# A change to a kernel

A Trainium2 kernel in Tile for eight cores. Each change is traced through the code before it is run; then its result is given, and at the end why.

## The inputs

From the reference program:

~~~python
D_MODEL = 1024
BATCH = 1
SEQ = 256
DEPTH = 2
N_META = 16
N_EVEN = (DEPTH + 1) // 2
N_ODD = DEPTH // 2
EPS = 1e-6
CONV_CH = D_MODEL // 2
CONV_WIDTH = 31
SB_HEADS = 8
SB_HEAD_DIM = 64
SB_WIDTH = SB_HEADS * SB_HEAD_DIM
Q_BLOCK = 128
EVEN_IN = 2 * CONV_CH + 3 * SB_WIDTH
EVEN_MIX = CONV_CH + SB_WIDTH
LRU_WIDTH = 1408
LRU_BLOCKS = 16
LRU_BLOCK_DIM = LRU_WIDTH // LRU_BLOCKS
LRU_CONV_WIDTH = 4
LRU_C = 8.0
D_FF = 2688
N_EXPERTS = 8
TOP_K = 2
D_FF_EXPERT = 3584
kernel_name = 'hybrid_conv_stickbreak_rglru_moe'
~~~

The reference program's inputs, by name, type and shape, before any split over the cores:

~~~text
x: bfloat16 [1, 256, 1024]
meta_tokens: bfloat16 [16, 1024]
mix_norm_even: bfloat16 [1, 1024]
w_in_even: bfloat16 [1, 1024, 2560]
conv_w: bfloat16 [1, 31, 512]
conv_b: bfloat16 [1, 512]
conv_ln_g: bfloat16 [1, 512]
conv_ln_b: bfloat16 [1, 512]
q_norm_g: bfloat16 [1, 64]
k_norm_g: bfloat16 [1, 64]
w_out_even: bfloat16 [1, 1024, 1024]
ffn_norm_even: bfloat16 [1, 1024]
ffn_w_gate: bfloat16 [1, 1024, 2688]
ffn_w_up: bfloat16 [1, 1024, 2688]
ffn_w_down: bfloat16 [1, 2688, 1024]
mix_norm_odd: bfloat16 [1, 1024]
w_in_odd: bfloat16 [1, 1024, 2816]
lru_conv_w: bfloat16 [1, 4, 1408]
lru_conv_b: bfloat16 [1, 1408]
gate_r_w: bfloat16 [1, 16, 88, 88]
gate_r_b: bfloat16 [1, 1408]
gate_i_w: bfloat16 [1, 16, 88, 88]
gate_i_b: bfloat16 [1, 1408]
lru_lambda: bfloat16 [1, 1408]
w_out_odd: bfloat16 [1, 1408, 1024]
ffn_norm_odd: bfloat16 [1, 1024]
router_w: bfloat16 [1, 1024, 8]
moe_w_gate: bfloat16 [1, 8, 1024, 3584]
moe_w_up: bfloat16 [1, 8, 1024, 3584]
moe_w_down: bfloat16 [1, 8, 3584, 1024]
~~~

## The kernel

This version passes the check below. Parts that the changes do not touch are left out, as marked.

~~~python
import numpy as np
import ml_dtypes
import concourse.bass as bass
from concourse import mybir
AF = mybir.ActivationFunctionType
ALU = mybir.AluOpType
BF = mybir.dt.bfloat16
F32 = mybir.dt.float32
I32 = mybir.dt.int32
U16 = mybir.dt.uint16
FH = mybir.dt.float16
EPS = 1e-6
GROUPS = [list(range(8))]
ALL = ("core_a", "core_b", "hbm")
PAIRS = ("core_a", "core_b")
LNEXP = "natural_log_exp_and_others"
T = 272
NT = 34
CAP = 256
NF = 14
TP = 36
TT = 8 * TP
# ... lines 23 to 36 left out
        "w_out_odd": (None, ALL, None),
        "moe_w_gate": (None, PAIRS, None, "hbm"),
        "moe_w_up": (None, PAIRS, None, "hbm"),
        "moe_w_down": (None, PAIRS, "hbm", None),
    }
def _constants():
    p = np.arange(128)[:, None]
    q = np.arange(128)[None]
    cols = {}
    cols["bd64"] = np.where(p // 64 == q // 64, 1.0 / 64, 0.0)
    c = np.arange(432)[None]
    base = np.where(c < 272, 0, np.where(c < 416, 272, 416))
    cols["mask"] = np.where(p >= c - base, -30000.0, 0.0)
    cols["nu"] = np.where(p >= q, -1.0, 0.0)
    cols["id2"] = (p % 64 == np.arange(64)[None]).astype(np.float32)
    cols["iota"] = np.broadcast_to(np.arange(1, CAP + 1)[None], (128, CAP)).astype(np.float32)
    j = np.arange(3)[None] * 12 + p % 12
    cols["valid"] = ((j < NT) & ~((p < 12) & (j < 16))).astype(np.float32)
    cols["us"] = (p < q).astype(np.float32)
    off, arrays, o = {}, [], 0
    for k, v in cols.items():
        off[k] = (o, v.shape[1])
        o += v.shape[1]
        arrays.append(v)
    return off, np.concatenate(arrays, axis=1).astype(ml_dtypes.bfloat16), np.eye(128).astype(ml_dtypes.bfloat16)
def kernel(tc, ins, outs):
    nc = tc.nc
    sy, ac, ve, po, pe = nc.sync, nc.scalar, nc.vector, nc.gpsimd, nc.tensor
    out = outs[0]
    pid = nc.partition_id()
    pair2 = pid // 2 * 2
    SYNC = mybir.DependencyInfo(mybir.DependencyClass.Sync, mybir.DependencyReason.DATA)
# ... lines 69 to 71 left out
    def after(late, early):
        tc.add_manual_dep(late.ins, early.ins.name, SYNC, reason="pace")
    with (
        tc.sbuf_pool(name="cst", bufs=1) as cst,
        tc.sbuf_pool(name="big", bufs=1) as big,
        tc.psum_pool(name="ps", bufs=7) as psp,
        tc.psum_pool(name="pw", bufs=1) as pswarm,
        tc.manual_schedule(),
    ):
        def bank(dt=F32):
            return psp.tile([128, 512 if dt == F32 else 1024], dt, name="bank")
        MU, MD, R0 = 57344, 2 * 57344, 3 * 57344
        LAY = {
            "wo": MD, "xt": MD + 16384, "win": MD + 22528, "xT": MD + 27648,
            "fg": MD + 32768, "fu": MD + 38144, "fd": MD + 43520, "wio": MD + 22528,
            "dl": MD + 55296, "woo": 49152, "junk2": 53248, "rbs": 106496, "agn": 107584, "gg": 106496, "tr": 108672, "ti": 110848,
            "htall": MD + 16384, "Pm": MD, "PG": MD + 4096,
            "send3a": MU, "send3b": MU + 2880, "rv4a": MU + 4608, "rv4b": MU + 7488, "otok0": MU + 9216, "otok1": MU + 10496,
            "of0": MU + 11264, "of1": MU + 11712, "ytm": MU + 20480, "otalla": MU + 28672, "otallb": MU + 40960,
        }
        def lay(base, *items):
            for nm, size in items:
                LAY[nm] = base
                base += (size + 31) // 32 * 32
            return base
        lay(R0, ("junk", 2048), ("sq", 544), ("rq", 1088), ("qh", 1088), ("zc", 1728), ("sp", 864), ("ww", 864),
            ("upad", 608), ("mix", 544), ("vtok", 384), ("dw", 2048), ("sg", 1088), ("selw", 1056), ("sel", 204), ("dge", 544), ("dgh", 544), ("dgl", 544),
            ("mixr", 544), ("xown", 1088))
        lay(R0, ("xc", 1088), ("lsq", 544), ("lrs", 136))
        for i in ("1", "2", "3"):
            LAY["hg" + i], LAY["sqn" + i] = 55296, 56384
        for i in ("1", "2"):
            lay(R0, ("hall" + i, 4352), ("send" + i, 4352))
        lay(R0 + 8704, ("hid", 1632), ("sl0", 1088), ("sl1", 1088), ("sl2", 1088), ("recv2", 4352))
        lay(R0 + 8704, ("xpad", 1100), ("xcv", 1088), ("aa", 2176), ("e2", 2176), ("yl", 1088), ("recv3", 4352))
        lay(R0, ("htok", 2080), ("xcmp0", 4096), ("xcmp1", 4096), ("GT", 2304), ("sm0", 1024), ("sm1", 1024), ("yT0", 1024),
            ("yT1", 1024), ("yT2", 1024), ("yT3", 1024), ("hidm0", 2048))
        class Arena:
            def tile(self, shape, dt, name):
                if name in LAY:
                    return big.tile(shape, dt, name=name, offset=LAY[name])
                return cst.tile(shape, dt, name=name)
        act = wts = Arena()
        ident = cst.tile([128, 128], BF, name="ident")
        C = cst.tile([128, carr.shape[1]], BF, name="C")
        xt = act.tile([128, 3, 1024], BF, name="xt")
        win = wts.tile([128, 8, 320], BF, name="win")
        vecA = cst.tile([32, 128], BF, name="vecA")
        vecB = cst.tile([64, 128], BF, name="vecB")
        vTG = cst.tile([128, 8], F32, name="vTG")
        vTA = cst.tile([128, 32], F32, name="vTA")
        vTB = cst.tile([128, 64], F32, name="vTB")
        rw = cst.tile([128, 8, 8], BF, name="rw")
        rwf = cst.tile([128, 8, 8], F32, name="rwf")
        def cc(name, rows=128, lo=0, n=None):
            o, w = off[name]
            return C[0:rows, o + lo:o + (w if n is None else lo + n)]
        def idt(rows=128, n=128):
            return ident[0:rows, 0:n]
        vecG = cst.tile([8, 128], BF, name="vecG")
        wrm = cst.tile([128, 512], BF, name="wrm")
        EPSB = cst.tile([128, 1], F32, name="EPSB")
# ... lines 134 to 138 left out
        sy.dma_start(out=xt[16:128, 0, :], in_=ins["x"][0, 0:112, :])
        sy.dma_start(out=ident[:], in_=itab[:, :])
        ac.dma_start(out=xt[0:16, 0, :], in_=ins["meta_tokens"][:, :])
        ac.dma_start(out=xt[0:16, 2, :], in_=ins["x"][0, 240:256, :])
        ac.preload_act_table_set(LNEXP)
        po.dma_start(out=vecG[:], in_=ins["mix_norm_even"][0].rearrange("(r c) -> r c", c=128))
        wi = ins["w_in_even"]
        def load_win(eng, slot, base):
            eng.dma_start(
                out=win[:, :, slot * 64:(slot + 1) * 64],
                in_=wi[0, :, bass.ds(pid * 64 + base, 64)].rearrange("(k p) c -> p k c", p=128),
            )
        load_win(sy, 0, 1024)
# ... lines 152 to 155 left out
        load_win(sy, 4, 2048)
        po.dma_start(out=vecA[0:15, :], in_=ins["conv_w"][0, 0:30, :].rearrange("(i j) c -> i (j c)", j=2))
        po.dma_start(out=vecA[15:16, 0:64], in_=ins["conv_w"][0, 30:31, :])
        po.dma_start(out=vecA[16:17, 0:64], in_=ins["conv_b"][:, :])
        po.dma_start(out=vecA[17:18, 0:64], in_=ins["q_norm_g"][:, :])
        po.dma_start(out=vecA[18:19, 0:64], in_=ins["k_norm_g"][:, :])
        T_ = {}
        mgt, mut, mdt = [None] * 8, [None] * 8, [None] * 14
        def gu_off(e, fc):
            return e * 28672 + fc * 8192
        def simple(nm, shape, view, src):
            def go():
                if nm not in T_:
                    T_[nm] = wts.tile(shape, BF, name=nm)
                return view(T_[nm]), src
            return go
        def gu(e, fc, kh, t):
            def go():
                lst, nm, o = ((mgt, "moe_w_gate", 0), (mut, "moe_w_up", MU))[t]
                n = 512 if fc < 3 else 256
                c = e * 4 + fc
                if lst[c] is None:
                    lst[c] = big.tile([128, 8, n], BF, name=f"{nm}{c}", offset=o + gu_off(e, fc))
                k0, k1 = (0, 8) if fc == 3 else (kh * 4, kh * 4 + 4)
                src = ins[nm][0, e, k0 * 128:k1 * 128, fc * 512:fc * 512 + n]
                return lst[c][:, k0:k1, :], src.rearrange("(k p) f -> p k f", p=128)
            return go
        DS = ((4, 5), (6, 7), (1, 2), (3, 0))
        def down(e, j):
            def go():
                mdt[j * 2 + e] = big.tile([128, NF, 256], BF, name=f"md{j}{e}", offset=MD + DS[j][e] * 7168)
                return mdt[j * 2 + e][:], ins["moe_w_down"][0, e, :, j * 256:(j + 1) * 256].rearrange("(f p) n -> p f n", p=128)
            return go
# ... lines 189 to 196 left out
        loads.append(simple("fd", [112, 3, 1024], lambda t: t[:], ins["ffn_w_down"][0].rearrange("(k p) n -> p k n", p=112)))
        for h, base in ((1, 1408 - 80), (0, 0)):
            loads.append(simple("wio", [128, 8, 512], lambda t, h=h: t[:, :, h * 256:(h + 1) * 256],
                                wid[0, :, bass.ds(pid * 176 + base, 256)].rearrange("(k p) c -> p k c", p=128)))
        loads.append(lambda: (rw[:], ins["router_w"][0].rearrange("(k p) e -> p k e", p=128)))
        def gu_all(e, fc):
            return [gu(e, fc, kh, t) for kh in range(2 if fc < 3 else 1) for t in range(2)]
# ... lines 204 to 213 left out
        load_at = [0]
        def prefetch(n, dep):
            for i in range(n):
                if load_at[0] < len(loads):
                    o, src = loads[load_at[0]]()
                    load_at[0] += 1
                    d = sy.dma_start(out=o, in_=src)
                    if i == 0 and dep is not None:
                        after(d, dep)
        prefetch(5, None)
        def load_vec(eng, r, nm, w_, n):
            eng.dma_start(out=vecB[r:r + n, 0:w_], in_=ins[nm][0].rearrange("(r c) -> r c", c=w_))
# ... lines 226 to 230 left out
        def exchange(dst, src, then=0, dep=None, **pattern):
            with tc.collective(replica_groups=GROUPS, sems=1, shared_outs=[dst]) as col:
                (recv,) = col.sems
                inc = col.remote_dma_broadcast_einops(dst, src, remote_sem=recv, **pattern)
                if then:
                    prefetch(then, dep or col.last_trigger)
                col.wait_inc(recv, inc, acquire=[dst])
        def rsqrt_small(dst, src_ps, tmp):
            ac.activation(tmp, src_ps, AF.Ln, bias=EPSB[0:tmp.shape[0], :])
            ac.activation(dst, tmp, AF.Exp, scale=-0.5)
        wps_ = pswarm.tile([128, 512], F32, name="wps_")
        ones = cst.tile([128, 128], BF, name="ones")
        cd = cst.tile([128, 128], BF, name="cd")
        c512 = cst.tile([64, 64], BF, name="c512")
        nones = cst.tile([128, 128], BF, name="nones")
        def warm(n):
            for _ in range(n):
                pe.matmul(wps_[:], wrm[:, 0:128], wrm[:], start=True, stop=True, skip_group_check=True)
        warm(8)
        ssq = act.tile([128, 3], F32, name="ssq")
        rst = act.tile([128, 3], F32, name="rst")
        junk = act.tile([128, 1024], BF, name="junk")
        junk2 = act.tile([128, 1024], BF, name="junk2")
        upad = act.tile([128, 304], FH, name="upad")
        vtok = act.tile([128, 3, 64], FH, name="vtok")
        ems = act.tile([128, 3], F32, name="ems")
        dge = act.tile([128, T], BF, name="dge")
        dgh = act.tile([128, T], BF, name="dgh")
        dgl = act.tile([128, T], BF, name="dgl")
        selw = act.tile([128, 528], BF, name="selw")
        sel = act.tile([128, 3, NT], BF, name="sel")
        ve.memset(ssq[:], 1.0)
        ve.memset(ones[:], 1.0)
        ve.memset(cd[:], 1.0 / 1024)
        ve.memset(c512[:], 1.0 / 512)
        ve.memset(nones[:], -1.0)
        ve.memset(upad[:], 0.0)
        ve.memset(vtok[:], 0.0)
        ve.memset(selw[:], 0.0)
        xT = act.tile([128, 8, T], FH, name="xT")
        ac.activation(junk[:], xt[:, 0, :], AF.Square, accum_out=ssq[:, 0:1])
        ve.scalar_tensor_tensor(out=junk2[:], in0=xt[:, 1, :], scalar=1.0, in1=xt[:, 1, :], op0=ALU.mult, op1=ALU.mult, accum_out=ssq[:, 1:2])
        ac.activation(junk[0:16, :], xt[0:16, 2, :], AF.Square, accum_out=ssq[0:16, 2:3])
        KG = ((0, 1, 2), (3, 4, 7), (5, 6))
        tbk = [bank(BF) for _ in KG]
        where = {k: tbk[g][:, i * T:(i + 1) * T] for g, ks in enumerate(KG) for i, k in enumerate(ks)}
        for k in range(8):
            pe.transpose(where[k][:, 256:272], xt[0:16, 2, k * 128:(k + 1) * 128], idt(16, 16))
        vb = bank(BF)
        pe.transpose(vb[:, 0:8], vecG[:, :], idt(8, 8))
        ve.tensor_copy(out=vTG[:], in_=vb[:, 0:8])
        for ks in KG:
            for k in ks:
                pe.transpose(where[k][:, 0:128], xt[:, 0, k * 128:(k + 1) * 128], idt())
                pe.transpose(where[k][:, 128:256], xt[:, 1, k * 128:(k + 1) * 128], idt())
        for k in range(8):
            if k in KG[1]:
                ac.activation(xT[:, k, :], where[k], AF.Copy, scale=vTG[:, k:k + 1])
            else:
                ve.tensor_scalar(out=xT[:, k, :], in0=where[k], scalar1=vTG[:, k:k + 1], scalar2=None, op0=ALU.mult)
        ve.tensor_scalar(out=ems[:], in0=ssq[:], scalar1=EPS / 1024, scalar2=EPS * EPS, op0=ALU.mult, op1=ALU.add)
        CH = ((0, 0, 128), (1, 128, 128), (2, 256, 16))
        for i, o, n in CH:
            ve.tensor_scalar(out=dge[:, o:o + n], in0=ident[:, 0:n], scalar1=ems[:, i:i + 1], scalar2=None, op0=ALU.mult)
        G1, G2 = bank(), bank()
        KO = (0, 1, 3, 2, 5, 4, 6, 7)
        for j, k in enumerate(KO):
            pe.matmul(G1[:, 0:T], win[:, k, 0:128], xT[:, k, :], start=j == 0, stop=j == 7)
        mq = bank()
        def g2(lo, hi):
            for j in range(lo, hi):
                pe.matmul(G2[:, 0:T], win[:, KO[j], 128:256], xT[:, KO[j], :], start=j == 0, stop=j == 7)
        g2(0, 4)
        va = bank(BF)
        pe.transpose(va[:, 0:32], vecA[:, :], idt(32, 32))
        ve.tensor_copy(out=vTA[:], in_=va[:, 0:32])
        pe.matmul(mq[:, 0:T], ones[:], dge[:], start=True, stop=False)
        ac.activation(rst[:], ssq[:], AF.Ln, scale=1.0 / 1024, bias=EPSB[:])
        ac.activation(rst[:], rst[:], AF.Exp, scale=-0.5)
        sq = act.tile([128, T], BF, name="sq")
        ac.activation(sq[:], G1[:, 0:T], AF.Square)
        pe.matmul(mq[:, 0:T], cc("bd64"), sq[:], start=False, stop=True)
        g2(4, 8)
        gq8 = cst.tile([64, 1], F32, name="gq8")
        ve.tensor_scalar(out=gq8[:], in0=vTA[0:64, 17:18], scalar1=vTA[0:64, 18:19], scalar2=0.125, op0=ALU.mult, op1=ALU.mult)
        for i, o, n in CH:
            ve.tensor_scalar(out=dgh[:, o:o + n], in0=ident[:, 0:n], scalar1=rst[:, i:i + 1], scalar2=None, op0=ALU.mult)
        for i, o, n in CH:
            ve.scalar_tensor_tensor(out=dgl[:, o:o + n], in0=ident[:, 0:n], scalar=rst[:, i:i + 1], in1=dgh[:, o:o + n], op0=ALU.mult, op1=ALU.subtract)
        zz = bank()
        W = 432
        pe.matmul(zz[:, 0:W], idt(), cc("mask"), start=True, stop=False, skip_group_check=True)
        rb = bank()
        pe.matmul(rb[:, 0:T], ones[:], dgh[:], start=True, stop=False)
        pe.matmul(rb[:, 0:T], ones[:], dgl[:], start=False, stop=True)
        vps = bank()
        for i, (o, n) in enumerate(((0, 128), (128, 128), (256, 16))):
            for k in range(8):
                pe.matmul(vps[0:n, i * 64:(i + 1) * 64], xT[:, k, o:o + n], win[:, k, 256:320], start=k == 0, stop=k == 7)
        rq = act.tile([128, T], F32, name="rq")
        ac.activation(rq[:], mq[:, 0:T], AF.Ln)
        ac.activation(rq[:], rq[:], AF.Exp, scale=-0.5)
        po.tensor_copy(out=selw[:, 256:384], in_=ident[:])
        for i in range(3):
            po.tensor_copy(out=sel[:, i, :], in_=selw[:, bass.ds(pid * NT + 256 - 128 * i, NT)])
        load_vec(po, 40, "lru_conv_b", 88, 2)
        load_vec(po, 42, "gate_r_b", 88, 2)
        load_vec(po, 44, "gate_i_b", 88, 2)
        load_vec(po, 46, "lru_lambda", 88, 2)
        po.dma_start(out=vecB[48:56, 0:88], in_=ins["lru_conv_w"][0].rearrange("j (b c) -> (j b) c", c=88))
        dw = wts.tile([128, 16, 64], BF, name="dw")
        po.tensor_tensor(out=dw[:], in0=cc("id2").unsqueeze(1).to_broadcast([128, 16, 64]),
                         in1=vTA[:, 0:16].unsqueeze(2).to_broadcast([128, 16, 64]), op=ALU.mult)
        rbs = act.tile([128, T], F32, name="rbs")
        agn = act.tile([128, T], F32, name="agn")
        ac.copy(rbs[:], rb[:, 0:T])
        qh = act.tile([64, 2, T], FH, name="qh")
        ve.scalar_tensor_tensor(out=qh[:, 0, :], in0=G1[0:64, 0:T], scalar=gq8[:], in1=rq[0:64, :], op0=ALU.mult, op1=ALU.mult)
        ve.tensor_tensor(out=qh[:, 1, :], in0=G1[64:128, 0:T], in1=rq[64:128, :], op=ALU.mult)
        sg = act.tile([64, T], F32, name="sg")
        ve.tensor_tensor(out=agn[:], in0=G2[:, 0:T], in1=rbs[:], op=ALU.mult)
        ve.tensor_scalar(out=sg[:], in0=agn[64:128, :], scalar1=-40.0, scalar2=None, op0=ALU.max)
        ac.activation(sg[:], sg[:], AF.Exp, scale=-1.0)
        pe.matmul(zz[:, 0:272], qh[:, 1, 0:128], qh[:, 0, :], start=False, stop=False, skip_group_check=True)
        pe.matmul(zz[:, 272:416], qh[:, 1, 128:256], qh[:, 0, 128:272], start=False, stop=False, skip_group_check=True)
        pe.matmul(zz[0:16, 416:432], qh[:, 1, 256:272], qh[:, 0, 256:272], start=False, stop=True, skip_group_check=True)
        zc = act.tile([128, W], F32, name="zc")
        sp = act.tile([128, W], FH, name="sp")
        ve.tensor_scalar(out=zc[:], in0=zz[:, 0:W], scalar1=40.0, scalar2=None, op0=ALU.min)
        ac.activation(zc[:], zc[:], AF.Exp)
        ac.activation(sg[:], sg[:], AF.Ln, bias=1.0)
# ... lines 362 to 366 left out
        for i, n in ((0, 128), (1, 128), (2, 16)):
            for m in range(8):
                pe.matmul(xo[:, m * NT:(m + 1) * NT], xt[0:n, i, m * 128:(m + 1) * 128], sel[0:n, i, :], start=i == 0 and m == 0,
                          stop=i == 2, skip_group_check=True)
        ve.scalar_tensor_tensor(out=sp[:], in0=zz[:, 0:W], scalar=60000.0, in1=zc[:], op0=ALU.min, op1=ALU.max)
        ve.tensor_tensor(out=upad[0:64, 30:30 + T], in0=agn[0:64, :], in1=sg[:], op=ALU.mult)
        po.tensor_tensor(out=upad[64:128, 29:29 + T], in0=agn[0:64, :], in1=sg[:], op=ALU.mult)
        ve.tensor_scalar(out=vtok[0:16, 2, :], in0=vps[0:16, 128:192], scalar1=rst[0:16, 2:3], scalar2=None, op0=ALU.mult)
        warm(4)
        cps = bank()
        def conv(lo, hi):
            for i in range(lo, hi):
                pe.matmul(cps[0:64, 0:T], dw[:, i, :], upad[:, 2 * i:2 * i + T], start=i == 0, stop=i == 15)
        pe.matmul(zz[:, 0:272], cc("nu"), sp[:, 0:272], start=False, stop=False, skip_group_check=True)
        pe.matmul(zz[:, 128:272], nones[:], sp[:, 272:416], start=False, stop=False, skip_group_check=True)
        pe.matmul(zz[:, 256:272], nones[:], sp[:, 416:432], start=False, stop=False, skip_group_check=True)
        pe.matmul(zz[:, 272:416], cc("nu"), sp[:, 272:416], start=False, stop=False, skip_group_check=True)
        pe.matmul(zz[:, 400:416], nones[:], sp[:, 416:432], start=False, stop=False, skip_group_check=True)
        pe.matmul(zz[:, 416:432], cc("nu"), sp[:, 416:432], start=False, stop=True, skip_group_check=True)
        conv(0, 6)
        ww = act.tile([128, W], FH, name="ww")
        ac.activation(ww[:], zz[:, 0:W], AF.Exp)
        mix = act.tile([128, T], FH, name="mix")
        ops = bank()
        pe.matmul(ops[64:128, 0:T], vtok[:, 0, :], ww[:, 0:272], start=True, stop=False, skip_group_check=True)
        pe.matmul(ops[64:128, 128:272], vtok[:, 1, :], ww[:, 272:416], start=False, stop=False, skip_group_check=True)
        pe.matmul(ops[64:128, 256:272], vtok[:, 2, :], ww[:, 416:432], start=False, stop=True, skip_group_check=True)
        conv(6, 16)
        ac.copy(mix[64:128, :], ops[64:128, 0:T])
        bmix = ve.tensor_scalar(out=mix[0:64, :], in0=cps[0:64, 0:T], scalar1=vTA[0:64, 16:17], scalar2=None, op0=ALU.add)
        mixr = act.tile([128, 8, NT], FH, name="mixr")
        exchange(mixr[:], mix[:].rearrange("p (s t) -> p s t", t=NT), then=2, dep=bmix, rearrange="R p S t -> S p R t")
        warm(4)
        lm = bank()
        for r in range(8):
            pe.matmul(lm[0:64, 0:NT], c512[:], mixr[0:64, r, :], start=r == 0, stop=r == 7)
        vb = bank(BF)
        pe.transpose(vb[:, 0:64], vecB[:, :], idt(64, 64))
        warm(2)
        xc = act.tile([64, 8, NT], F32, name="xc")
        ve.tensor_tensor(out=xc[:], in0=mixr[0:64, :, :], in1=lm[0:64, 0:NT].unsqueeze(1).to_broadcast([64, 8, NT]), op=ALU.subtract)
        ve.tensor_copy(out=vTB[:], in_=vb[:, 0:64])
        wo = T_["wo"]
        lsq = act.tile([64, 8, NT], BF, name="lsq")
        ac.activation(lsq[:], xc[:], AF.Square)
        lam = cst.tile([88, 8], F32, name="lam")
        hb = cst.tile([88, 4], F32, name="hb")
        ve.tensor_scalar(out=lam[:, 0:2], in0=vTB[0:88, 46:48], scalar1=-1.0, scalar2=None, op0=ALU.mult)
        ve.tensor_scalar(out=lam[:, 2:4], in0=lam[:, 0:2], scalar1=40.0, scalar2=None, op0=ALU.min)
# ... lines 416 to 418 left out
        for r in range(8):
            pe.matmul(lv[0:64, 0:NT], c512[:], lsq[:, r, :], start=r == 0, stop=r == 7)
        warm(6)
        ve.tensor_tensor(out=xc[:], in0=xc[:], in1=vTB[0:64, 24:32].unsqueeze(2).to_broadcast([64, 8, NT]), op=ALU.mult)
        lrs = act.tile([64, NT], F32, name="lrs")
        rsqrt_small(lrs[:], lv[0:64, 0:NT], lrs[:])
        ac.preload_act_table_set("silu_and_others")
        b1 = ve.tensor_tensor(out=xc[:], in0=xc[:], in1=lrs[:].unsqueeze(1).to_broadcast([64, 8, NT]), op=ALU.mult)
        ve.tensor_tensor(out=xc[:], in0=xc[:], in1=vTB[0:64, 32:40].unsqueeze(2).to_broadcast([64, 8, NT]), op=ALU.add)
        prefetch(2, b1)
        ac.activation(mixr[0:64, :, :], xc[:], AF.Silu)
        ac.preload_act_table_set(LNEXP)
        xown = act.tile([128, 8, NT], F32, name="xown")
        ve.tensor_copy(out=xown[:], in_=xo[:, 0:T].rearrange("p (m t) -> p m t", t=NT))
# ... lines 433 to 436 left out
        ve.tensor_tensor(out=lam[:, 2:4], in0=lam[:, 2:4], in1=lam[:, 0:2], op=ALU.max)
        ve.tensor_scalar(out=lam[:, 4:6], in0=lam[:, 2:4], scalar1=-4.0, scalar2=None, op0=ALU.mult)
        ve.tensor_scalar(out=lam[:, 6:8], in0=lam[:, 2:4], scalar1=-8.0, scalar2=None, op0=ALU.mult)
        ve.tensor_scalar(out=hb[:], in0=vTB[0:88, 42:46], scalar1=0.5, scalar2=None, op0=ALU.mult)
        h1 = act.tile([128, 8, NT], F32, name="h1")
        ve.tensor_tensor(out=h1[:], in0=wps[:, 0:T].rearrange("p (m t) -> p m t", t=NT), in1=xown[:], op=ALU.add)
        def norm_stats(h, name):
            sq = act.tile([128, 8, NT], BF, name="sqn" + name)
            ac.activation(sq[:], h[:], AF.Square)
            st = bank()
            for m in range(8):
                pe.matmul(st[:, 0:NT], cd[:], sq[:, m, :], start=m == 0, stop=m == 7)
            rs = act.tile([128, NT], F32, name="rs" + name)
            rsqrt_small(rs[:], st[:, 0:NT], rs[:])
            return rs
        last = [None]
        def norm(h, g0, name, dt=FH):
            hg = act.tile([128, 8, NT], F32, name="hg" + name)
            ve.tensor_tensor(out=hg[:], in0=h[:], in1=vTB[:, g0:g0 + 8].unsqueeze(2).to_broadcast([128, 8, NT]), op=ALU.mult)
            rs = norm_stats(h, name)
            hn = act.tile([128, 8, NT], dt, name="hn" + name)
            last[0] = ve.tensor_tensor(out=hn[:], in0=hg[:], in1=rs[:].unsqueeze(1).to_broadcast([128, 8, NT]), op=ALU.mult)
            return hn, hg, rs
        def gather_all(hn, name, then):
            hall = act.tile([128, 8, 8, NT], FH, name="hall" + name)
            exchange(hall[:].rearrange("p r m t -> p r (m t)"), hn[:].rearrange("p m t -> p (m t)"), then=then, dep=last[0], repeat="R p f -> S p R f")
            return hall
        def reduce_to_owner(send, h, name, then):
            recv = act.tile([128, 8, T], BF, name="recv" + name)
            exchange(recv[:], send[:].rearrange("p s m t -> p s (m t)"), then=then, dep=last[0], rearrange="R p S f -> S p R f")
            sm = bank()
            for r in range(8):
                pe.matmul(sm[:, 0:T], idt(), recv[:, r, :], start=r == 0, stop=r == 7)
            hn = act.tile([128, 8, NT], F32, name="h" + name)
            ins_ = ve.tensor_tensor(out=hn[:], in0=sm[:, 0:T].rearrange("p (m t) -> p m t", t=NT), in1=h[:], op=ALU.add)
            return hn, ins_
        warm(4)
        hn1 = norm(h1, 0, "1")[0]
        ac.preload_act_table_set("silu_and_others")
        hall1 = gather_all(hn1, "1", 3)
        warm(12)
        htall = act.tile([128, 3, 1024], BF, name="htall")
        Pm = act.tile([128, 2, 3, CAP], BF, name="Pm")
        dl = wts.tile([88, 8, 88], BF, name="dl")
        for i in range(8):
            po.tensor_scalar(out=dl[:, i, :], in0=idt(88, 88), scalar1=vTB[0:88, 48 + i:49 + i], scalar2=None, op0=ALU.mult)
        po.memset(htall[:], 0.0)
        po.memset(Pm[:], 0.0)
        fg, fu, fd = T_["fg"], T_["fu"], T_["fd"]
        hid = act.tile([112, 3, T], BF, name="hid")
        for f in range(3):
# ... lines 488 to 492 left out
            sl = act.tile([112, T], F32, name=f"sl{f}")
            b2 = ac.activation(sl[:], gp[0:112, 0:T], AF.Silu)
            if f == 0:
                prefetch(6, b2)
            ve.tensor_tensor(out=hid[:, f, :], in0=sl[:], in1=up[0:112, 0:T], op=ALU.mult)
        ac.preload_act_table_set(LNEXP)
        send1 = act.tile([128, 8, 8, NT], BF, name="send1")
        for m in range(8):
# ... lines 501 to 506 left out
            else:
                last[0] = ac.copy(send1[:, :, m, :], srcv)
        warm(9)
        h2, b3 = reduce_to_owner(send1, h1, "2", 2)
        prefetch(3, b3)
        hn2 = norm(h2, 8, "2")[0]
        ac.preload_act_table_set("exp_and_others")
        hall2 = gather_all(hn2, "2", 2)
        po.tensor_copy(out=rwf[:], in_=rw[:])
        warm(11)
        wio, woo, gr, gi = T_["wio"], T_["woo"], T_["gr"], T_["gi"]
        xpad = act.tile([88, 2, 3 + T], FH, name="xpad")
        po.memset(xpad[:], 0.0)
        def xproj(b):
            xp = bank()
            for k in range(8):
                pe.matmul(xp[0:88, 0:T], wio[:, k, 336 + b * 88:424 + b * 88], hall2[:, :, k, :], start=k == 0, stop=k == 7)
            b4 = ac.copy(xpad[:, b, 3:3 + T], xp[0:88, 0:T])
            if b == 0:
                prefetch(4, b4)
        xcv = act.tile([88, 2, T], FH, name="xcv")
        gg = act.tile([88, 2, T], F32, name="gg")
        tr = act.tile([88, 2, T], F32, name="tr")
        ti = act.tile([88, 2, T], F32, name="ti")
        aa = act.tile([88, 2, T], F32, name="aa")
        e2 = act.tile([88, 2, T], F32, name="e2")
        def conv4(b):
            cp = bank()
            for j in range(4):
                pe.matmul(cp[0:88, 0:T], dl[:, 2 * j + b, :], xpad[:, b, j:j + T], start=j == 0, stop=j == 3)
            ac.activation(xcv[:, b, :], cp[0:88, 0:T], AF.Identity, bias=vTB[0:88, 40 + b:41 + b])
        def gproj(b):
            g_ = bank()
            for k in range(8):
                pe.matmul(g_[0:88, 0:T], wio[:, k, b * 88:88 + b * 88], hall2[:, :, k, :], start=k == 0, stop=k == 7)
            return g_
        def gate(b, w_, t_, o):
            rp = bank()
            pe.matmul(rp[0:88, 0:T], w_[:, b, :], xcv[:, b, :], start=True, stop=True)
            return lambda: ac.activation(t_[:, b, :], rp[0:88, 0:T], AF.Tanh, scale=0.5, bias=hb[:, o + b:o + b + 1])
# ... lines 547 to 549 left out
        conv4(1)
        r0, i0, r1, i1 = gate(0, gr, tr, 0), gate(0, gi, ti, 2), gate(1, gr, tr, 0), gate(1, gi, ti, 2)
        g01 = [gproj(0), gproj(1)]
        r0()
# ... lines 554 to 559 left out
        for b in range(2):
            ve.tensor_tensor(out=e2[:, b, :], in0=aa[:, b, :], in1=aa[:, b, :], op=ALU.mult)
            ac.activation(e2[:, b, :], e2[:, b, :], AF.Sqrt, scale=-0.9999997, bias=1.0)
        ac.preload_act_table_set("gelu_apprx_tanh_and_others")
        for b in range(2):
            ac.activation(gg[:, b, :], g01[b][0:88, 0:T], AF.Gelu_apprx_tanh)
        ac.preload_act_table_set(LNEXP)
        for b in range(2):
            ve.scalar_tensor_tensor(out=ti[:, b, :], in0=ti[:, b, :], scalar=1.0, in1=xcv[:, b, :], op0=ALU.add, op1=ALU.mult)
        yl = act.tile([88, 2, T], BF, name="yl")
        send2 = act.tile([128, 8, 8, NT], BF, name="send2")
        dps = [bank() for _ in range(6)]
        warm(8)
        def scan(b):
            ve.tensor_tensor_scan(out=aa[:, b, :], data0=aa[:, b, :], data1=ti[:, b, :], initial=0.0, op0=ALU.mult, op1=ALU.add)
        ve.tensor_tensor(out=ti[:, 0, :], in0=ti[:, 0, :], in1=e2[:, 0, :], op=ALU.mult)
        scan(0)
        prefetch(2, ve.tensor_tensor(out=ti[:, 1, :], in0=ti[:, 1, :], in1=e2[:, 1, :], op=ALU.mult))
        ve.tensor_tensor(out=yl[:, 0, :], in0=aa[:, 0, :], in1=gg[:, 0, :], op=ALU.mult)
        scan(1)
        ve.tensor_tensor(out=yl[:, 1, :], in0=aa[:, 1, :], in1=gg[:, 1, :], op=ALU.mult)
        for m in range(6):
            pe.matmul(dps[m][:, 0:T], woo[:, 0, m * 128:(m + 1) * 128], yl[:, 0, :], start=True, stop=False)
        for m in range(8):
            if m < 6:
                dp = dps[m]
            else:
                dp = bank()
                pe.matmul(dp[:, 0:T], woo[:, 0, m * 128:(m + 1) * 128], yl[:, 0, :], start=True, stop=False)
            pe.matmul(dp[:, 0:T], woo[:, 1, m * 128:(m + 1) * 128], yl[:, 1, :], start=False, stop=True)
            srcv = dp[:, 0:T].rearrange("p (s t) -> p s t", t=NT)
            if m % 2 == 0:
                ve.tensor_scalar(out=send2[:, :, m, :], in0=srcv, scalar1=0.5, scalar2=None, op0=ALU.mult)
            else:
                last[0] = ac.activation(send2[:, :, m, :], srcv, AF.Copy, scale=0.5)
        warm(9)
        h3, b5 = reduce_to_owner(send2, h2, "3", 2)
        warm(2)
        htok = act.tile([TP, 1024], BF, name="htok")
        lgt = cst.tile([TP, 8], F32, name="lgt")
        lgall = cst.tile([96, 3, 8], F32, name="lgall")
        po.memset(htok[:], 0.0)
        po.memset(lgt[:], 0.0)
        hb3 = act.tile([128, 8, NT], BF, name="hb3")
        hg3 = act.tile([128, 8, NT], F32, name="hg3")
        sq3 = act.tile([128, 8, NT], BF, name="sqn3")
        g3 = vTB[:, 16:24].unsqueeze(2).to_broadcast([128, 8, NT])
        ve.tensor_tensor(out=hg3[:], in0=h3[:], in1=g3, op=ALU.mult)
        ac.activation(sq3[:], h3[:], AF.Square)
        ve.tensor_tensor(out=hb3[:], in0=h3[:], in1=g3, op=ALU.mult)
# ... lines 610 to 615 left out
        for m in range(8):
            pe.transpose(tbs[m // 4][0:NT, m % 4 * 128:(m % 4 + 1) * 128], hb3[:, m, :], idt())
        rs3 = act.tile([NT, 1], F32, name="rs3")
        rsqrt_small(rs3[:], st3[0:NT, 0:1], rs3[:])
        ve.tensor_scalar(out=lgt[0:NT, :], in0=lp[0:NT, 0:8], scalar1=rs3[:], scalar2=None, op0=ALU.mult)
        ac.activation(htok[0:NT, 0:512], tbs[0][0:NT, 0:512], AF.Copy, scale=rs3[:])
        ve.tensor_scalar(out=htok[0:NT, 512:1024], in0=tbs[1][0:NT, 0:512], scalar1=rs3[:], scalar2=None, op0=ALU.mult)
# ... lines 623 to 629 left out
        MB = [bank() for _ in range(4)]
        FB = [bank() for _ in range(2)]
        for b_ in MB:
            z_ = ac.copy(b_[:], wrm[:])
            if b_ is MB[0]:
                prefetch(len(loads) - load_at[0] - 3, z_)
        warm(6)
        NP = 96
        lgo = act.tile([NP, 2, 3], F32, name="lgo")
        l2 = act.tile([NP, 3, 8], F32, name="l2")
        m12 = act.tile([NP, 2, 3], F32, name="m12")
        dd = act.tile([NP, 3, 3], F32, name="dd")
        ge = act.tile([NP, 2, 3], F32, name="ge")
        mk_ = act.tile([NP, 2, 3], F32, name="mk_")
        mkb = act.tile([NP, 2, 3], BF, name="mkb")
        lgv = lgall[:]
        def over_e(ap, n=2):
            return ap.unsqueeze(1).to_broadcast([NP, n, 3])
        ve.tensor_reduce(out=m12[:, 0, :], in_=lgv, axis=mybir.AxisListType.X, op=ALU.max)
        ve.tensor_tensor(out=l2[:], in0=lgv, in1=m12[:, 0, :].unsqueeze(2).to_broadcast([NP, 3, 8]), op=ALU.is_ge)
        ve.tensor_copy(out=lgo[:].rearrange("p e s -> p s e"), in_=lgv[:, :, bass.ds(pair2, 2)])
        ve.scalar_tensor_tensor(out=l2[:], in0=l2[:], scalar=-1e30, in1=lgv, op0=ALU.mult, op1=ALU.add)
        ve.tensor_tensor(out=dd[:, 0:2, :], in0=lgo[:], in1=over_e(m12[:, 0, :]), op=ALU.subtract)
        ve.tensor_reduce(out=m12[:, 1, :], in_=l2[:], axis=mybir.AxisListType.X, op=ALU.max)
        ve.tensor_tensor(out=mk_[:], in0=lgo[:], in1=over_e(m12[:, 1, :]), op=ALU.is_ge)
        ve.tensor_tensor(out=mkb[:], in0=mk_[:], in1=over_e(cc("valid", NP)), op=ALU.mult)
        ve.tensor_tensor(out=dd[:, 2, :], in0=m12[:, 1, :], in1=m12[:, 0, :], op=ALU.subtract)
        ac.activation(dd[:], dd[:], AF.Exp)
        pt = bank()
        o1 = ones[0:NP, 0:NP]
        pe.matmul(pt[0:NP, 8:14], o1, mkb[:], start=True, stop=True, skip_group_check=True)
        pq = pt[0:NP, 0:6].rearrange("p (e s) -> p e s", s=3)
        pe.matmul(pq, cc("us", NP, 0, NP), mkb[:], start=False, stop=False, skip_group_check=True)
        pe.matmul(pq[:, :, 1:3], o1, mkb[:, :, 0:1].to_broadcast([NP, 2, 2]), start=False, stop=False, skip_group_check=True)
        pe.matmul(pq[:, :, 2:3], o1, mkb[:, :, 1:2], start=False, stop=True, skip_group_check=True)
        warm(3)
        cnt = act.tile([1, 4], F32, name="cnt")
        cni = act.tile([1, 4], I32, name="cni")
        ve.tensor_reduce(out=cnt[:, 0:2], in_=pt[0:1, 8:14].rearrange("p (e s) -> p e s", s=3), axis=mybir.AxisListType.X, op=ALU.add)
        ve.tensor_scalar(out=cni[:, 0:2], in0=cnt[:, 0:2], scalar1=2.0, scalar2=None, op0=ALU.max)
        pos = act.tile([NP, 2, 3], F32, name="pos")
        ve.scalar_tensor_tensor(out=pos[:], in0=pq, scalar=1.0, in1=mkb[:], op0=ALU.add, op1=ALU.mult)
        def one_hot(e):
            for g in range(3):
                ve.tensor_scalar(out=Pm[0:NP, e, g, :], in0=cc("iota", NP), scalar1=pos[:, e, g:g + 1], scalar2=None, op0=ALU.is_equal)
        one_hot(0)
        ve.tensor_scalar(out=cnt[:, 2:4], in0=cnt[:, 0:2], scalar1=128.0, scalar2=None, op0=ALU.is_gt)
        ve.tensor_scalar(out=cni[:, 2:4], in0=cnt[:, 2:4], scalar1=TT - 2.0, scalar2=2.0, op0=ALU.mult, op1=ALU.add)
        for b_ in FB:
            ac.copy(b_[:], wrm[:])
        shr = [pe.shape_register(i) for i in range(4)]
        def to_shapes(lo, hi, most):
            _, regs = nc.values_load_multi_w_load_instructions(
                cni[0:1, lo:hi], engines=[mybir.EngineType.PE], min_val=2, max_val=most,
                skip_runtime_bounds_check_because="counts of 256 tokens, raised to at least 2")
            for i, reg in zip(range(lo, hi), regs):
                pe.move_shape([shr[i]], [[(1, reg)]])
        to_shapes(0, 2, CAP)
        def dyn(ap, i):
            return ap.shape_from_register(shr[i])
        def either(m, out_, in_):
            if m % 2 == 0:
                return ac.copy(out_, in_)
            return ve.tensor_copy(out=out_, in_=in_)
        xcmp = [None, None]
        def gather(e):
            xcmp[e] = act.tile([128, 8, CAP], BF, name=f"xcmp{e}")
            for m in range(4):
                for g in range(3):
                    for h in range(2):
                        c_ = (2 * m + h) * 128
                        pe.matmul(dyn(MB[m][:, h * CAP:(h + 1) * CAP], e), htall[:, g, c_:c_ + 128], dyn(Pm[:, e, g, :], e),
                                  start=g == 0 and h == 0, stop=g == 2, skip_group_check=True)
            for m in range(4):
                src = MB[m][:].rearrange("p (m n) -> p m n", n=CAP)
                either(m, xcmp[e][:, m * 2:m * 2 + 2, :], src)
        gather(0)
        ac.preload_act_table_set("silu_and_others")
        one_hot(1)
        ve.tensor_scalar(out=dd[:, 2, :], in0=dd[:, 2, :], scalar1=1.0, scalar2=None, op0=ALU.add)
        ve.reciprocal(dd[:, 2, :], dd[:, 2, :])
        ve.tensor_tensor(out=ge[:], in0=dd[:, 0:2, :], in1=over_e(dd[:, 2, :]), op=ALU.mult)
        to_shapes(2, 4, TT)
        hidm = [None] * 8
        PG = None
        GT = None
        def hid(F):
            e, f = divmod(F, NF)
            return hidm[e * 4 + f // 4][:, f % 4, :]
        for F in range(2 * NF):
            e, f = divmod(F, NF)
            c = e * 4 + f // 4
            if F == 2:
                gather(1)
                prefetch(2, None)
            if F == 0:
                PG = act.tile([NP, 2, 3, CAP], BF, name="PG")
                for e_ in range(2):
                    for g in range(3):
                        po.tensor_scalar(out=PG[:, e_, g, :], in0=Pm[0:NP, e_, g, :], scalar1=ge[:, e_, g:g + 1], scalar2=None, op0=ALU.mult)
            if F in (11, 13):
                if F == 11:
                    GT = act.tile([128, 2, 2, TT], BF, name="GT")
                e_ = (F - 11) // 2
                gb = bank(BF)
                for h in range(2):
                    for g in range(3):
                        o = h * TT + g * NP
                        pe.transpose(gb[:, o:o + NP], PG[:, e_, g, h * 128:(h + 1) * 128], idt(NP, NP))
                ac.copy(GT[:, e_, :, :], gb[:, 0:2 * TT].rearrange("p (h t) -> p h t", t=TT))
                if F == 13:
                    prefetch(100, None)
            fb = FB[F % 2] if F < 4 else (FB + MB)[F % 6]
            gp, up = fb[:, 0:CAP], fb[:, CAP:2 * CAP]
            if f % 4 == 0:
                o = LAY["hidm0"] if c == 0 else gu_off((c - 1) // 4, (c - 1) % 4)
                hidm[c] = big.tile([128, 4, CAP], BF, name=f"hidm{c}", offset=o)
            fs = slice(f % 4 * 128, (f % 4 + 1) * 128)
            for k in range(8):
                pe.matmul(dyn(gp, e), mgt[c][:, k, fs], dyn(xcmp[e][:, k, :], e), start=k == 0, stop=k == 7, skip_group_check=True)
            for k in range(8):
                pe.matmul(dyn(up, e), mut[c][:, k, fs], dyn(xcmp[e][:, k, :], e), start=False, stop=k == 7, skip_group_check=True)
            sl = act.tile([128, CAP], F32, name=f"sm{F % 2}")
            ac.activation(sl[:], gp, AF.Silu)
            ve.tensor_tensor(out=hid(F), in0=sl[:], in1=up, op=ALU.mult)
        NM = (5, 3)
        M0 = (0, 5)
        send3 = [act.tile([128, 8, NM[h], TP], BF, name="send3" + "ab"[h]) for h in range(2)]
        rv4 = [act.tile([128, 8, NM[h] * TP], BF, name="rv4" + "ab"[h]) for h in range(2)]
        ytm = act.tile([128, 4, 1024], BF, name="ytm")
        yTs = [None] * 8
        def take(m):
            if m < 7:
                yTs[m] = act.tile([128, 2 * CAP], BF, name=f"yT{m % 4}")
                either(m, yTs[m][:], bank_of(m)[:])
        def scatter(m):
            yb = bank(BF)
            for i in range(4):
                pe.transpose(yb[:, i * 128:(i + 1) * 128], yTs[m][:, i * 128:(i + 1) * 128], idt())
            for k, w_ in ((0, 4),) if m < 7 else ((0, 2), (2, 2)):
                either(m + 1 + k // 2, ytm[:, k:k + w_, m * 128:(m + 1) * 128],
                       yb[:, k * 128:(k + w_) * 128].rearrange("p (i d) -> p i d", d=128))
        def combine(m):
            op = bank()
            ms = slice(m * 128, (m + 1) * 128)
            pe.matmul(op[:, 0:TT], ytm[:, 0, ms], GT[:, 0, 0, :], start=True, stop=False)
            pe.matmul(op[:, 0:TT], ytm[:, 2, ms], GT[:, 1, 0, :], start=False, stop=False)
            for e in range(2):
# ... lines 778 to 786 left out
        otall = [act.tile([NT, 8, NM[h] * 128], BF, name="otall" + "ab"[h]) for h in range(2)]
        otok = [None, None]
        def own_add(h):
            n = NM[h] * TP
            sm = bank()
            for r in range(8):
                pe.matmul(sm[:, 0:n], idt(), rv4[h][:, r, :], start=r == 0, stop=r == 7)
            return sm
        def own_out(h, sm):
            n = NM[h] * TP
            of = act.tile([128, NM[h], NT], BF, name=f"of{h}")
            ve.tensor_tensor(out=of[:], in0=sm[:, 0:n].rearrange("p (m t) -> p m t", t=TP)[:, :, 0:NT],
                             in1=h3[:, M0[h]:M0[h] + NM[h], :], op=ALU.add)
            tb = bank(BF)
            for m in range(NM[h]):
                pe.transpose(tb[0:NT, m * 128:(m + 1) * 128], of[:, m, :], idt())
            otok[h] = act.tile([NT, NM[h] * 128], BF, name=f"otok{h}")
            hw_ = NM[h] // 2 * 128
            ac.copy(otok[h][:, 0:hw_], tb[0:NT, 0:hw_])
            ve.tensor_copy(out=otok[h][:, hw_:NM[h] * 128], in_=tb[0:NT, hw_:NM[h] * 128])
        def bank_of(m, e=0):
            return MB[2] if (m, e) == (7, 1) else MB[(m + 2) % 4]
        def down_mm(m, F):
            e, f = divmod(F, NF)
            w_ = mdt[m // 2 * 2 + e][:, f, m % 2 * 128:(m % 2 + 1) * 128]
            pe.matmul(dyn(bank_of(m, e)[:, e * CAP:(e + 1) * CAP], e), w_, dyn(hid(F), e), start=F == 0 or (m == 7 and f == 0),
                      stop=f == NF - 1, skip_group_check=True)
# ... lines 814 to 821 left out
        yTs[7] = act.tile([128, 2 * CAP], BF, name="yT3")
# ... lines 823 to 840 left out
            def send(h):
                i4[h] = col.remote_dma_broadcast_einops(rv4[h][:], send3[h][:].rearrange("p s m t -> p s (m t)"), remote_sem=q4[h],
                                                        rearrange="R p S f -> S p R f")
            def give(h):
                io[h] = col.remote_dma_broadcast_einops(otall[h][:], otok[h][:], remote_sem=qo[h], repeat="R p f -> S p R f")
# ... lines 846 to 861 left out
~~~

## The check

Each version is built for the chip and then run in the instruction-level simulator with its race detector on. The run must end, and the outputs must be finite and agree with the reference within bounds. A version can fail by a data race, a semaphore race, a deadlock, NaN or inf, wrong values, a read of memory that it has not written, or a refusal by the build. The simulator fills memory that was never written with NaN and refuses most reads of bytes that still belong to an earlier tile. Tile gives a tile its slot at its first write; tiles of one tag take their slots in the order in which the code first writes them, while other ready work may be reordered; a deadlock over slots is found when the kernel is built.

## Change 1, to the kernel above

~~~diff
--- before.py
+++ after.py
@@ -43,16 +43,11 @@
     p = np.arange(128)[:, None]
     q = np.arange(128)[None]
     cols = {}
-    cols["bd64"] = np.where(p // 64 == q // 64, 1.0 / 64, 0.0)
-    c = np.arange(432)[None]
-    base = np.where(c < 272, 0, np.where(c < 416, 272, 416))
-    cols["mask"] = np.where(p >= c - base, -30000.0, 0.0)
     cols["nu"] = np.where(p >= q, -1.0, 0.0)
     cols["id2"] = (p % 64 == np.arange(64)[None]).astype(np.float32)
     cols["iota"] = np.broadcast_to(np.arange(1, CAP + 1)[None], (128, CAP)).astype(np.float32)
     j = np.arange(3)[None] * 12 + p % 12
     cols["valid"] = ((j < NT) & ~((p < 12) & (j < 16))).astype(np.float32)
-    cols["us"] = (p < q).astype(np.float32)
     off, arrays, o = {}, [], 0
     for k, v in cols.items():
         off[k] = (o, v.shape[1])
@@ -97,7 +92,7 @@
         lay(R0, ("junk", 2048), ("sq", 544), ("rq", 1088), ("qh", 1088), ("zc", 1728), ("sp", 864), ("ww", 864),
             ("upad", 608), ("mix", 544), ("vtok", 384), ("dw", 2048), ("sg", 1088), ("selw", 1056), ("sel", 204), ("dge", 544), ("dgh", 544), ("dgl", 544),
             ("mixr", 544), ("xown", 1088))
-        lay(R0, ("xc", 1088), ("lsq", 544), ("lrs", 136))
+        lay(R0 + 11808, ("xc", 1088), ("lsq", 544), ("lrs", 136))
         for i in ("1", "2", "3"):
             LAY["hg" + i], LAY["sqn" + i] = 55296, 56384
         for i in ("1", "2"):
@@ -240,6 +235,9 @@
             ac.activation(dst, tmp, AF.Exp, scale=-0.5)
         wps_ = pswarm.tile([128, 512], F32, name="wps_")
         ones = cst.tile([128, 128], BF, name="ones")
+        bd64 = cst.tile([128, 128], BF, name="bd64")
+        far = cst.tile([128, 128], BF, name="far")
+        us = cst.tile([128, 128], BF, name="us")
         cd = cst.tile([128, 128], BF, name="cd")
         c512 = cst.tile([64, 64], BF, name="c512")
         nones = cst.tile([128, 128], BF, name="nones")
@@ -261,6 +259,10 @@
         sel = act.tile([128, 3, NT], BF, name="sel")
         ve.memset(ssq[:], 1.0)
         ve.memset(ones[:], 1.0)
+        po.tensor_scalar(out=far[:], in0=ident[:], scalar1=30000.0, scalar2=None, op0=ALU.mult)
+        ve.memset(bd64[:], 0.0)
+        ve.memset(bd64[0:64, 0:64], 1.0 / 64)
+        ve.memset(bd64[64:128, 64:128], 1.0 / 64)
         ve.memset(cd[:], 1.0 / 1024)
         ve.memset(c512[:], 1.0 / 512)
         ve.memset(nones[:], -1.0)
@@ -309,7 +311,7 @@
         ac.activation(rst[:], rst[:], AF.Exp, scale=-0.5)
         sq = act.tile([128, T], BF, name="sq")
         ac.activation(sq[:], G1[:, 0:T], AF.Square)
-        pe.matmul(mq[:, 0:T], cc("bd64"), sq[:], start=False, stop=True)
+        pe.matmul(mq[:, 0:T], bd64[:], sq[:], start=False, stop=True)
         g2(4, 8)
         gq8 = cst.tile([64, 1], F32, name="gq8")
         ve.tensor_scalar(out=gq8[:], in0=vTA[0:64, 17:18], scalar1=vTA[0:64, 18:19], scalar2=0.125, op0=ALU.mult, op1=ALU.mult)
@@ -319,7 +321,8 @@
             ve.scalar_tensor_tensor(out=dgl[:, o:o + n], in0=ident[:, 0:n], scalar=rst[:, i:i + 1], in1=dgh[:, o:o + n], op0=ALU.mult, op1=ALU.subtract)
         zz = bank()
         W = 432
-        pe.matmul(zz[:, 0:W], idt(), cc("mask"), start=True, stop=False, skip_group_check=True)
+        for k, (o, n) in enumerate(((0, 128), (272, 128), (416, 16))):
+            pe.matmul(zz[:, o:o + n], far[:], cc("nu", 128, 0, n), start=k == 0, stop=False, skip_group_check=True)
         rb = bank()
         pe.matmul(rb[:, 0:T], ones[:], dgh[:], start=True, stop=False)
         pe.matmul(rb[:, 0:T], ones[:], dgl[:], start=False, stop=True)
@@ -475,6 +478,7 @@
         ac.preload_act_table_set("silu_and_others")
         hall1 = gather_all(hn1, "1", 3)
         warm(12)
+        po.tensor_scalar(out=us[:], in0=cc("nu"), scalar1=1.0, scalar2=None, op0=ALU.add)
         htall = act.tile([128, 3, 1024], BF, name="htall")
         Pm = act.tile([128, 2, 3, CAP], BF, name="Pm")
         dl = wts.tile([88, 8, 88], BF, name="dl")
@@ -513,7 +517,7 @@
         ac.preload_act_table_set("exp_and_others")
         hall2 = gather_all(hn2, "2", 2)
         po.tensor_copy(out=rwf[:], in_=rw[:])
-        warm(11)
+        warm(8)
         wio, woo, gr, gi = T_["wio"], T_["woo"], T_["gr"], T_["gi"]
         xpad = act.tile([88, 2, 3 + T], FH, name="xpad")
         po.memset(xpad[:], 0.0)
@@ -523,7 +527,7 @@
                 pe.matmul(xp[0:88, 0:T], wio[:, k, 336 + b * 88:424 + b * 88], hall2[:, :, k, :], start=k == 0, stop=k == 7)
             b4 = ac.copy(xpad[:, b, 3:3 + T], xp[0:88, 0:T])
             if b == 0:
-                prefetch(4, b4)
+                prefetch(7, b4)
         xcv = act.tile([88, 2, T], FH, name="xcv")
         gg = act.tile([88, 2, T], F32, name="gg")
         tr = act.tile([88, 2, T], F32, name="tr")
@@ -574,7 +578,7 @@
             ve.tensor_tensor_scan(out=aa[:, b, :], data0=aa[:, b, :], data1=ti[:, b, :], initial=0.0, op0=ALU.mult, op1=ALU.add)
         ve.tensor_tensor(out=ti[:, 0, :], in0=ti[:, 0, :], in1=e2[:, 0, :], op=ALU.mult)
         scan(0)
-        prefetch(2, ve.tensor_tensor(out=ti[:, 1, :], in0=ti[:, 1, :], in1=e2[:, 1, :], op=ALU.mult))
+        ve.tensor_tensor(out=ti[:, 1, :], in0=ti[:, 1, :], in1=e2[:, 1, :], op=ALU.mult)
         ve.tensor_tensor(out=yl[:, 0, :], in0=aa[:, 0, :], in1=gg[:, 0, :], op=ALU.mult)
         scan(1)
         ve.tensor_tensor(out=yl[:, 1, :], in0=aa[:, 1, :], in1=gg[:, 1, :], op=ALU.mult)
@@ -592,8 +596,9 @@
                 ve.tensor_scalar(out=send2[:, :, m, :], in0=srcv, scalar1=0.5, scalar2=None, op0=ALU.mult)
             else:
                 last[0] = ac.activation(send2[:, :, m, :], srcv, AF.Copy, scale=0.5)
-        warm(9)
+        warm(6)
         h3, b5 = reduce_to_owner(send2, h2, "3", 2)
+        prefetch(1, b5)
         warm(2)
         htok = act.tile([TP, 1024], BF, name="htok")
         lgt = cst.tile([TP, 8], F32, name="lgt")
@@ -659,7 +664,7 @@
         o1 = ones[0:NP, 0:NP]
         pe.matmul(pt[0:NP, 8:14], o1, mkb[:], start=True, stop=True, skip_group_check=True)
         pq = pt[0:NP, 0:6].rearrange("p (e s) -> p e s", s=3)
-        pe.matmul(pq, cc("us", NP, 0, NP), mkb[:], start=False, stop=False, skip_group_check=True)
+        pe.matmul(pq, us[0:NP, 0:NP], mkb[:], start=False, stop=False, skip_group_check=True)
         pe.matmul(pq[:, :, 1:3], o1, mkb[:, :, 0:1].to_broadcast([NP, 2, 2]), start=False, stop=False, skip_group_check=True)
         pe.matmul(pq[:, :, 2:3], o1, mkb[:, :, 1:2], start=False, stop=True, skip_group_check=True)
         warm(3)
~~~

### Trace

1. Hunks in order.
 - `_constants`: `bd64`, `mask`, `us` leave `cols`. `C` goes from 128+432+128+64+256+3+128 = 1139 to 128+64+256+3 = 451 bf16 columns.
 - `lay(R0 + 11808, ("xc"...)`: `xc`, `lsq`, `lrs` move.
 - New `cst` tiles `bd64`, `far`, `us`, 256 bytes each per partition.
 - `far` filled on `po` from `ident`; `bd64` by three `ve.memset`.
 - The `mq` matmul reads `bd64[:]`.
 - The mask matmul into `zz` becomes three, on columns 0:128, 272:400, 416:432.
 - `us` filled on `po` from `cc("nu")`.
 - `warm(11)` to 8, `warm(9)` to 6 before `h3`.
 - `prefetch(4, b4)` to 7; the 2 at the scan go; `prefetch(1, b5)` added.
 - The router's prefix matmul reads `us`.

2. New offsets in `C`: `nu` 0:128, `id2` 128:192, `iota` 192:448, `valid` 448:451. `cc` takes them from `off`, so remaining readers follow. No printed line calls `cc` with a removed name. The load of `C` lies in left-out lines; a fixed column split there cannot be seen, so nothing is concluded from it. Space: -1376 + 768 bytes, smaller.

3. `far`: `po.tensor_scalar(out=far[:], in0=ident[:], scalar1=30000.0...)`. Both operands are SBUF, legal for GpSimd. `ident` comes from `sy.dma_start(out=ident[:], in_=itab[:, :])`, printed earlier, so Tile makes the Pool instruction wait for it. Does that wait hold back something `ident` depends on? The load is on `sy` and waits for nothing on Pool, so no cycle.

4. `bd64`: 0 everywhere, then 1/64 in [0:64, 0:64] and [64:128, 64:128], the blocks with equal `p // 64`. Starts at partitions 0 and 64 are legal; all three writes are on `ve` and their overlap is a tracked dependency. `ones` is written just beside them and is untouched. The `mq` matmul reads [128,128] bf16, the old shape.

5. Values of the new mask. `far` is 30000·I, symmetric, so far.T @ nu is 30000·nu: -30000 (rounded to bf16) where p >= q. Old mask: p >= c - base.
 - Base 0: columns 0..127 identical; for c from 128 to 271 no partition reaches c, so the old value was 0.
 - Base 272: columns 272..399 correspond to q = 0..127; 400..415 had 0.
 - Base 416: 416..431 correspond to q = 0..15, `n` = 16.
 The values agree in every column.

6. Are columns 128:272 and 400:416, now unwritten by the mask, read stale? Trip k=0 has `start=True` on 0:128. The Trainium skill's PSUM page says such a matmul clears the bits of the whole 2 KiB bank in the quadrants written; `far` gives M=128, so all four quadrants. Trips k=1 and k=2 have `start=False`, find clear bits, overwrite and set them.
 Next, `pe.matmul(zz[:, 0:272], qh[:, 1, 0:128], qh[:, 0, :], start=False...)` adds in 0:128 and overwrites in 128:272; the written bits are per column here, so this instruction, which carries `skip_group_check=True`, may do both. `zz[:, 272:416]` adds in 272:400 and overwrites in 400:416, again with M=128.
 `zz[0:16, 416:432]` writes only 16 partitions, but the third mask matmul wrote all 128 there, so partitions 16..127 hold -30000 and partitions 0..15 accumulate.

7. Does another `start` fall into that bank between? `rb`, `vps` and the others are separate `bank()` tiles, each a full bank. The sequence on PE stays in program order, and the page says matmuls complete in that order. By the read `in0=zz[:, 0:W]` all 432 columns are written on all 128 partitions. The uninitialised-PSUM suspicion fails.

8. `us`: nu + 1 is 0 where p >= q and 1 where p < q, the old `us`. `nu` is in SBUF, written by the load of `C`. The write stands after `hall1`; the only reader, `us[0:NP, 0:NP]`, comes much later. Legal on GpSimd.

9. Layout of the moved tiles, relative to R0: `junk` 0, `sq` 2048, `rq` 2592, `qh` 3680, `zc` 4768, `sp` 6496, `ww` 7360, `upad` 8224, `mix` 8832, `vtok` 9376, `dw` 9760, `sg` 11808, `selw` 12896, `sel` 13952, `dge` 14176, `dgh` 14720, `dgl` 15264, `mixr` 15808, `xown` 16352.
 So `xc` is 11808..12896, exactly `sg`; `lsq` 12896..13440 and `lrs` 13440..13576 lie in `selw`. Is either old tile still needed? `sg` is last read by the two `upad` products, on `ve` and `po`; `selw` is last read by the three `sel` copies on `po`. `xc` is first written after the exchange of `mix`, and `mix[0:64]` depends on `upad` through `conv`. Tile orders first writes behind the release of both. `mixr` and `xown`, live with `xc`, do not overlap it.

10. Next owners of those bytes: `sl0` 10336..11424, `sl1` 11424..12512, `sl2` 12512..13600, `recv2` from 13600. `lrs` ends at 13576, so the remotely written `recv2` does not touch the moved tiles. `xc` is last read by the `Silu` into `mixr`, far ahead of `sl1`. `hall1` at 0..4352 no longer shares bytes with `xc`. This closes.

11. Prefetch counts. Up to `gather_all(hn2...)`: 5+2+2+3+6+2+3+2 = 25, unchanged. Old: 29 at `b4`, 31 at the scan, 33 at the reduce into `h3`. New: 32 at `b4`, 34 at the reduce, 35 after `b5`. The later `len(loads) - load_at[0] - 3` still stops three from the end, so the tail (`prefetch(2)`, `prefetch(100)`) gets the same loads as before.

12. Can an earlier load claim bytes a later-written activation needs? That would be a slot cycle. The risky areas are gate expert 1: chunk 2 at 45056..53248 over `woo` (49152), chunk 3 at 53248..57344 over `hg3`/`sqn3`; and up expert 1: chunk 2 at 102400..110592 over `gg` and `tr`, chunk 3 over `tr` and `ti`.
 Part of the list is left out. The names read from `T_` or visible are `wo`, `fg`, `fu`, `fd`, two `wio`, `rw`, `woo`, `gr`, `gi`: at least 10 loads that are not gate or up pieces, all needed by the second gather or nearby. If every one is among the first 32, at most 22 gate/up pieces are out at `b4`. Expert 0 has 4+4+4+2 = 14, and chunks 0 and 1 of expert 1 have 8: 22. In ascending order this stops exactly before chunk 2.

13. Loads 33 and 34, in the exchange of `send2`, wait on `last[0]`, the copy of the last `dp`, so `woo` and `gg` have been read by then. Load 35 is after `b5`; in ascending order it is at most piece 25 of 28, still chunk 2. `hg3` conflicts only with gate chunk 3, piece 27 at the earliest pair position. So `hg3`, written after `b5`, is not blocked in that order. The order itself is in left-out lines.

14. `prefetch(1, b5)`: `b5` is the returned `ve` instruction, defined on the line above. The `sy` queue waits on a DVE add that does not need any later `sy` load. The removed prefetch at the scan took only its dependency with it. The `warm` matmuls write `wps_`, which has its own pool and no reader in the changed lines.

15. Weighing. Mask values, written bits, `us`, `bd64` and the moved layout all hold from printed lines. The riskiest new access is the read of `zz` columns 128:272, closed by the bank-wide clear of `start=k == 0` and the overwriting `zz[:, 0:272]` matmul. The residual doubts are the unseen load order, where a too-early chunk would give a slot cycle, and the unseen load of `C`. The printed counts fit, so the forecast is that the version passes.

Verdict before the run: it passes the check (chance of passing: 82 in 100).

### Result

The version passed the check.

## Why change 1 passed

A near version read memory that it had not written, or went out of bounds:

~~~text
concourse.bass_interp.WorkerFailure: Worker process crashed during simulation: 1 (exit code 1), 2 (exit code 1), 3 (exit code 1), 4 (exit code 1), 5 (exit code 1), 6 (exit code 1), 7 (exit code 1), 8 (exit code 1)
Worker 1 raised RuntimeError: Attempt to read data for sbuf tensor far_166 (id: 24) accessed memory that's uninitialized
(The other workers' errors are in this exception's `raised`, and on stderr.)
~~~

From that version to this one:

~~~diff
--- before.py
+++ after.py
@@ -260,4 +260,5 @@
         ve.memset(ssq[:], 1.0)
         ve.memset(ones[:], 1.0)
+        po.tensor_scalar(out=far[:], in0=ident[:], scalar1=30000.0, scalar2=None, op0=ALU.mult)
         ve.memset(bd64[:], 0.0)
         ve.memset(bd64[0:64, 0:64], 1.0 / 64)
@@ -333,5 +334,4 @@
         ac.activation(rq[:], mq[:, 0:T], AF.Ln)
         ac.activation(rq[:], rq[:], AF.Exp, scale=-0.5)
-        po.tensor_scalar(out=far[:], in0=ident[:], scalar1=30000.0, scalar2=None, op0=ALU.mult)
         po.tensor_copy(out=selw[:, 256:384], in_=ident[:])
         for i in range(3):
~~~

The place most likely to break is the new mask operand. `far` is a fresh `cst` tile whose only writer is `po.tensor_scalar(out=far[:], in0=ident[:], scalar1=30000.0...)`, and the matmuls `pe.matmul(zz[:, o:o + n], far[:], cc("nu", 128, 0, n), start=k == 0...)` read all of it.

In this version the Pool line stands after `ve.memset(ones[:], 1.0)`, ahead of those matmuls in the code, so the tracked dependency makes TensorE wait for it.

The near version has the same line after the two `rq` activations, which come later in the code than the mask matmuls. The read is then recorded before any write, and the run stops with "Attempt to read data for sbuf tensor far_166 (id: 24) accessed memory that's uninitialized". The two versions differ only in that line's place.

The values hold as well: `far` is 30000 times the identity and `nu` is -1 where p >= q, which gives the old mask. `start=k == 0` clears the bank's written bits in all four quadrants, so columns 128:272 and 400:416 are overwritten by the following `qh` matmuls.

The trace in hindsight. The forecast was right. Step 3 names the sole writer of `far` but checks only that its operands are legal for GpSimd, that it waits for `ident` and that this wait closes no cycle; that the write precedes the matmuls in code is never said, though this is what the near run turns on. Steps 5 and 6 carry values and PSUM bits correctly. Step 11 recounts to 25, 32, 34, 35 against the old 25, 29, 31, 33. Step 9's offsets recount correctly. Steps 12 and 13 rest on an assumed load order in left-out lines, and step 2 leaves the load of `C` open; the pass settles both doubts for this build.

To carry over. When a loaded constant is replaced by one computed on chip, check that the line that writes the new tile stands before its first reader in the code, since Tile orders a read only behind writes already traced.
